# A change to a kernel

A Trainium2 kernel in raw Bass. Each change is traced through the code before it is run; then its result is given, and at the end why.

## The inputs

From the reference program:

~~~python
D_MODEL = 1024
BATCH = 1
SEQ = 512
DEPTH = 2
HEAD_DIM = 64
N_HEADS_A = 8
N_HEADS_B = 8
WIDTH_A = N_HEADS_A * HEAD_DIM
WIDTH_B = N_HEADS_B * HEAD_DIM
DILATED_CONFIGS = ((128, 1), (512, 4), (2048, 16))
SEG = 128
Q_BLOCK = 128
RET_HEADS = 4
RET_QK_DIM = D_MODEL // RET_HEADS
RET_V_DIM = 2 * D_MODEL // RET_HEADS
RET_CHUNK = 128
MLP_HIDDEN = 4 * D_MODEL
RMS_EPS = 1e-6
GN_EPS = 1e-6
EVEN_IN = 3 * WIDTH_A + 3 * WIDTH_B + N_HEADS_B
ODD_IN = 6 * D_MODEL
N_EVEN = (DEPTH + 1) // 2
N_ODD = DEPTH // 2
kernel_name = "hybrid_dilated_fox_retention_trunk"
_drawn_inputs = setup_inputs
def setup_inputs(seed: int = 0) -> dict:
    key = jax.random.key(seed)
    ks = jax.random.split(key, 12)
    f32 = jnp.float32
    out_scale = (2.0 * DEPTH) ** -0.5
    def dense(k, shape, fan_in, scale=1.0):
        return jax.random.normal(k, shape, f32) * (scale * fan_in ** -0.5)
    return {
        "x": jax.random.normal(ks[0], (BATCH, SEQ, D_MODEL), f32),
        "norm_mix_g": 1.0 + 0.02 * jax.random.normal(ks[1], (DEPTH, D_MODEL), f32),
        "norm_ffn_g": 1.0 + 0.02 * jax.random.normal(ks[2], (DEPTH, D_MODEL), f32),
        "even_w_in": dense(ks[3], (N_EVEN, D_MODEL, EVEN_IN), D_MODEL),
        "even_b_f": 2.0 + 0.5 * jax.random.normal(ks[4], (N_EVEN, N_HEADS_B), f32),
        "even_w_out": dense(ks[5], (N_EVEN, WIDTH_A + WIDTH_B, D_MODEL), WIDTH_A + WIDTH_B, out_scale),
        "odd_w_in": dense(ks[6], (N_ODD, D_MODEL, ODD_IN), D_MODEL),
        "odd_w_out": dense(ks[7], (N_ODD, 2 * D_MODEL, D_MODEL), 2 * D_MODEL, out_scale),
        "ffn_w_in": dense(ks[8], (DEPTH, D_MODEL, MLP_HIDDEN), D_MODEL),
        "ffn_w_out": dense(ks[9], (DEPTH, MLP_HIDDEN, D_MODEL), MLP_HIDDEN, out_scale),
        "final_g": 1.0 + 0.02 * jax.random.normal(ks[10], (D_MODEL,), f32),
    }
def setup_inputs(seed=0):
    import zlib
    import numpy as np
    out = dict(_drawn_inputs(seed))
    spreads = {}
    factors = {'norm_mix_g': 3.677, 'norm_ffn_g': 3.289, 'final_g': 2.927}
    for name, (base, spread) in spreads.items():
        noise = np.random.default_rng([zlib.crc32(name.encode()), seed]).standard_normal(out[name].shape)
        drawn = base * np.exp(spread * noise) if base else spread * noise
        out[name] = jnp.asarray(drawn.astype(out[name].dtype))
    for name, factor in factors.items():
        out[name] = (out[name] * factor).astype(out[name].dtype)
    return out
~~~

## The kernel

This version passes the check below. Parts that the changes do not touch are left out, as marked.

~~~python
from contextlib import ExitStack
import numpy as np
import concourse.bass as bass
from concourse import mybir
F32 = mybir.dt.float32
F32R = mybir.dt.float32r
BF16 = mybir.dt.bfloat16
ALU = mybir.AluOpType
ACT = mybir.ActivationFunctionType
P = 128
S = 512
D = 1024
TT = S // P
KT = D // P
HD = 64
# ... lines 16 to 20 left out
CHUNKS = HID // D
# ... lines 22 to 25 left out
PAN_O = 8
PAN_END = PAN_O + 4 * RH
JOB_O = 4 * PAN_O + 1
JOB_END = JOB_O + 20 * RH
AEV_O = 24
LEV_O = 16
DEV_O = 9
DEV_END = DEV_O + 8 * RH
A11, A12, S1, S4, S2, S3, A22 = ("A11", "A12", "S1", "S4", "S2", "S3", "A22")
B11, B21, T1, B22, T2, T3, T4 = ("B11", "B21", "T1", "B22", "T2", "T3", "T4")
# ... lines 36 to 48 stand in the diff
PAIRS = ((0, 1), (2, 3), (0, 2), (1, 3))
MLP_END_ORDER = (2, 3, 0, 1)
# ... lines 51 to 54 left out
    if norm in (0, 2):
# ... lines 56 to 63 left out
def use_done(use, t=1):
# ... lines 65 to 67 left out
def added(g, i, t=1):
    return 14 * g + 2 * i + t + 1
# ... lines 70 to 77 stand in the diff
GATE_JOB = 4
GATE_COLS = 32 + NFOX
# ... lines 80 to 113 left out
OFF = {3: 0, 2: 512, 1: 896, 0: 1152}
# ... lines 115 to 119 left out
def out_order(at, q):
    return (q % 2, q // 2) if isinstance(at, int) else (q // 4, q % 4)
def trunk(nc, x_in, norm_mix_g, norm_ffn_g, even_w_in, even_b_f, even_w_out, odd_w_in, odd_w_out,
# ... lines 123 to 131 left out
    with ExitStack() as ctx:
        def sb(name, shape, dt=F32):
            return ctx.enter_context(nc.sbuf_tensor(name, shape, dt))
        def sem(name):
            return ctx.enter_context(nc.semaphore(name))
# ... lines 137 to 140 left out
        x = sb("x", [P, TT, D])
# ... lines 142 to 148 left out
        x_q = nc.alloc_sbuf_tensor_at("x_q", [P, TT * D], F32R, offset=x_at)
# ... lines 150 to 197 left out
        LOW, HIGH = slice(0, 256), slice(256, 512)
        H_BLOCK = {A11: 0, A12: 1, A22: 3, S1: 4, S4: 5, S2: 6, S3: 7}
        def a_blocks(stage):
            first, second = hf[:, 0:4], hf[:, 4:8]
# ... lines 202 to 210 left out
        def panel_part(s, a, k):
            return w_slots[PAIRS[s][k // 4]][:, a, k % 4, :]
# ... lines 213 to 216 left out
        def residual_part(i, t):
            rows, cols = PRODUCTS[i][4]
            return x[:, 2 * rows + t, 512 * cols:512 * cols + 512]
        def hidden_part(j, b, tokens):
            return hf[:, 4 * j + 2 * b:4 * j + 2 * b + 2, tokens]
        def pair_of(first, b):
            return bank[first + b][:, :].rearrange("p (k n) -> p k n", k=2)
# ... lines 224 to 226 left out
        y_sb = arena[:, 6656:8704].rearrange("p (t n) -> p t n", t=TT)
# ... lines 228 to 232 left out
        bank = [ctx.enter_context(nc.psum_tensor(f"bank{i}", [P, 512], F32)) for i in range(8)]
# ... lines 234 to 236 left out
        job_done = sem("job_done")
        aev = sem("aev")
        lev = sem("lev")
        dev = sem("dev")
        x_landed = [sem(f"x_landed{t}") for t in range(TT)]
# ... lines 242 to 286 left out
        t_made = {v: [sem(f"t_made_{v}_{half}") for half in range(2)] for v in (T1, T2, T3, T4)}
        h_copied = sem("h_copied")
# ... lines 289 to 295 stand in the diff
        s_made = sem("s_made")
        a_hi = sem("a_hi")
# ... lines 298 to 317 left out
        def _(sp):
            def load_x(t):
                sp.dma_start(x[:, t, :], x_tiles[t]).then_inc(x_landed[t], 16)
            def quarter(n, c, srcs):
                if isinstance(n, int) and n == PAN_O:
# ... lines 323 to 331 left out
                elif not (isinstance(n, int) and n == 0):
                    sp.wait_ge(lo_split, 4 * n + c - 3)
                for e, src in enumerate(srcs):
                    dst = raw[:, c, e, :]
                    if len(src.shape) == 3:
                        dst = dst.rearrange("p (w n) -> p w n", w=2)
                    sp.dma_start(dst, src).then_inc(raw_landed[c], 16)
# ... lines 339 to 346 left out
            def e_panel(n):
# ... lines 348 to 350 left out
                if kind == "qk":
# ... lines 352 to 355 left out
            first = e_panel(0)
            quarter(0, 0, first[0:2])
            quarter(0, 1, first[2:4])
            load_x(1)
            for c in range(2, 4):
                quarter(0, c, first[2 * c:2 * c + 2])
            load_x(2)
            load_x(3)
            with nc.allow_non_contiguous_dma(reason="eight biases, one a partition"):
                for dst, src in ((causal, c_causal), (delta, c_delta), (lncount, c_lncount),
                                 (bias_f[:, :], even_b_f.rearrange("a f -> f a"))):
                    sp.dma_start(dst, src).then_inc(const_landed, 16)
# ... lines 368 to 372 left out
            for t in range(TT):
                load_x(t)
            def block_in(stage, name, k, n):
                layer, c = stage // (2 * CHUNKS), stage // 2 % CHUNKS
                tile = 2 if name == "B12" else raw_tile(stage, name)
                for half in range(2):
                    if stage % (2 * CHUNKS) == 0:
                        if tile < 2:
                            sp.wait_ge(lo_split, 4 * ((PAN_O, PAN_END)[layer] - 1) + 2 * tile + half + 1)
                        else:
                            sp.wait_ge(job_done, (JOB_O - 4, JOB_END - 8)[layer])
# ... lines 384 to 398 left out
                    src = w[r0 + 256 * half:r0 + 256 * half + 256, c0:c0 + 512].rearrange("(k p) n -> p k n", p=P)
                    dst = raws[tile][:, 1024 * half:1024 * half + 1024].rearrange("p (k n) -> p k n", k=2)
                    sp.dma_start(dst, src).then_inc(m_landed[2 * tile + half], 16)
# ... lines 402 to 425 left out
            for t in range(TT - 1):
                sp.wait_ge(xn_ready, 16 + t + 1)
                sp.dma_start(out_tiles[token_tile(4, t)], xn_end[:, t % 2, :]).then_inc(out_saved[t % 2], 16)
            for f in range(2):
                half = slice(512 * f, 512 * f + 512)
                sp.wait_ge(xn_ready, 16 + TT + f)
                sp.dma_start(out_tiles[token_tile(4, TT - 1)][:, half], xn_end[:, 1, half]).then_inc(out_saved[1], 16)
# ... lines 433 to 435 left out
        def _(pe):
            def job(parity, stat, mov, slot_waits, kts=KT, first=None):
                for k in range(kts):
                    slot_waits(k)
                    for n, (a, b) in enumerate(PASSES):
                        mm = pe.matmul(bank[parity][:, :] if first is None else bank[parity][0:first, :],
                                       stat(k, a), mov(k, b),
                                       start=(k == 0 and n == 0), stop=(k == kts - 1 and n == 2))
                mm.then_inc(job_done, 1)
# ... lines 445 to 451 left out
            def turn_xn(norm, t):
                pe.wait_ge(xn_ready, 4 * norm + t + 1)
                for b in range(2):
                    if t >= 2:
                        if norm in (1, 3):
                            pe.wait_ge(h_copied, 8 * (norm // 2) + 2 * (t - 2) + b + 1)
                        else:
                            pe.wait_ge(hT_lo, ht_count(norm, t - 2, b))
                    dst = bank[4 + 2 * (t % 2) + b]
                    for k in range(4):
                        mm = pe.transpose(dst[:, P * k:P * k + P],
                                          xn_of(norm)[:, t % 2, P * (4 * b + k):P * (4 * b + k) + P], ident[:, :])
                    mm.then_inc(xnT_done, 1)
            def first_panel():
                for turn, half in enumerate((1, 0)):
                    pe.wait_ge(hT_lo, HT_BASE[2] + 4 * turn + 4)
                    for q in range(4):
                        if turn == 0 and q in (1, 2):
                            turn_xn(2, 1 + q)
                        if turn == 0 and q >= 2:
                            pe.wait_ge(p_added, added(CHUNKS - 1, 6, q - 2))
                        c = 256 * half
                        for k in range(KT):
# ... lines 475 to 481 stand in the diff
                            mm.then_inc(job_done, 1)
            def first_stage(g, i):
# ... lines 484 to 491 stand in the diff
                    else:
# ... lines 493 to 498 stand in the diff
                            pe.wait_ge(dev, 5 if layer == 0 else DEV_END)
# ... lines 500 to 504 left out
                    elif i == 2:
                        if g % CHUNKS:
                            pe.wait_ge(p_added, added(g - 1, 3, b))
# ... lines 508 to 516 stand in the diff
                        for k in range(4):
                            if b == 0 and m == 0 and k % 2 == 0:
                                pe.wait_ge(m_lo, 2 * use + k // 2 + 1)
                            for n, (p, q) in enumerate(PASSES):
                                c = P * (2 * b + m)
                                mm = pe.matmul(bank[first + b][:, 256 * m:256 * m + 256],
# ... lines 523 to 525 left out
                    mm.then_inc(p_done, 1)
            def second_stage(g, i, t):
                first, starts, (dg, before), _, _, _ = PRODUCTS[i]
                use = 14 * g + 7 + i
# ... lines 530 to 536 stand in the diff
                    pe.wait_ge(h_copied, 8 * (g // CHUNKS) + 8)
                if t == 0:
                    pe.wait_ge(a_lo, 7 * g + i + 1)
                for k in range(4):
                    if t == 0 and k % 2 == 0:
                        pe.wait_ge(m_lo, 2 * use + k // 2 + 1)
                    for n, (a, b) in enumerate(PASSES):
                        mm = pe.matmul(bank[first + t][:, :], a_ring[a_slot(g, i)][:, a, k, P * t:P * t + P],
                                       w_slots[use_slot(use)][:, b, k, :],
                                       start=(starts and k == 0 and n == 0), stop=(k == 3 and n == 2), skip_group_check=True)
# ... lines 547 to 555 stand in the diff
                        if g == CHUNKS - 1 and i == 6:
                            if t == 0:
                                pe.wait_ge(p_added, added(g, 3))
                            turn_xn(2, t)
# ... lines 560 to 566 left out
            def scores_unit(h, u):
# ... lines 568 to 571 left out
                if u == 0:
                    pe.wait_ge(lev, e_lev(e_job_of(h // 2, 1)))
# ... lines 574 to 581 left out
                for tb in UNITS[u]:
                    n = P * (tb + 1)
                    tokens = slice(P * tb, P * tb + P)
                    pe.matmul(dst[:, col:col + n], q_stack[:, st, head, tokens], k_stack[:, st, head, 0:n],
                              start=True, stop=False)
                    mm = pe.matmul(dst[:, col:col + n], q_stack[:, st, head, tokens], k_lo[:, st, head, 0:n],
                                   start=False, stop=not fox)
                    if fox:
                        mm = pe.matmul(dst[:, col + n - P:col + n], ident_bf[:, :], causal_bf[:, :],
                                       start=False, stop=True)
                    col += n
                mm.then_inc(score_done, 1)
# ... lines 594 to 596 left out
            def turn_prob(h, u):
# ... lines 598 to 603 left out
                for tb in UNITS[u]:
                    for s in range(tb + 1):
                        mm = pe.transpose(dst[:, col:col + P], prob[:, h % 2, OFF[tb] + P * s:OFF[tb] + P * s + P],
                                          ident[:, :])
                        col += P
                mm.then_inc(ptT_done, 1)
            def gather_values(h):
# ... lines 611 to 613 left out
                for u in range(3):
                    pt_wait(h, u)
                    for tb in UNITS[u]:
                        for s in range(tb + 1):
                            c = P * tb + HD * (h % 2)
                            o = OFF[tb] + P * s
                            mm = pe.matmul(bank[6][:, c:c + HD], probT[:, o:o + P],
                                           v_sb[:, s, HD * (h % 8):HD * (h % 8) + HD],
                                           start=(s == 0), stop=(s == tb))
                mm.then_inc(pv_done, 1)
            def turn_output(pair):
# ... lines 625 to 627 left out
                for t in range(TT):
                    mm = pe.transpose(bank[7][:, P * t:P * t + P], o_sb[:, P * t:P * t + P], ident[:, :])
                mm.then_inc(oT_done, 1)
            def out_part(j, ks):
                n = 6 + (j - e_first_job(6)) // 4
                w, t = (n + 1) % 2, (j - e_first_job(6)) % 4
                for k in ks:
# ... lines 635 to 638 left out
                    for i, (a, b) in enumerate(PASSES):
                        mm = pe.matmul(bank[out_bank(j)][:, :], oT[a][:, k, P * t:P * t + P], panel_part(w, b, k),
                                       start=(k == 0 and i == 0), stop=(k == KT - 1 and i == 2))
                if ks[-1] == KT - 1:
                    mm.then_inc(job_done, 1)
            def e_job_free(j):
# ... lines 645 to 651 left out
                elif p < 25:
                    pe.wait_ge(lev, e_lev(p))
                else:
                    pe.wait_ge(dev, 1 + p - 24)
            def value_part(q, c):
                pe.wait_ge(lo_split, c + 1)
                pe.wait_ge(hT_lo, 2 * q + 1 + c // 2)
                for k in (2 * c, 2 * c + 1):
                    for i, (a, b) in enumerate(PASSES):
                        mm = pe.matmul(bank[e_bank(q)][:, :], hT[a][:, k, P * q:P * q + P], panel_part(1, b, k),
                                       start=(k == 0 and i == 0), stop=(k == KT - 1 and i == 2))
                if c == 3:
                    mm.then_inc(job_done, 1)
# ... lines 665 to 676 left out
            def project(j, k, stat, mov):
                if k == 0:
                    e_job_free(j)
                for i, (a, b) in enumerate(PASSES):
                    mm = pe.matmul(bank[e_bank(j)][:, :], stat(k, a), mov(k, b), start=(k == 0 and i == 0),
                                   stop=(k == KT - 1 and i == 2))
                if k == KT - 1:
                    mm.then_inc(job_done, 1)
            pe.wait_ge(wf_lo, 1)
            e_job_free(GATE_JOB)
            for k in range(KT):
                mm = pe.matmul(bank[GATE_JOB % 2][0:GATE_COLS, :], wf_stack[:, k, :], hT[0][:, k, :],
# ... lines 689 to 693 left out
            mm.then_inc(job_done, 1)
            def k_tile(j, k):
# ... lines 696 to 706 left out
                if E_PANELS[n][0] == "v":
                    project(j, k, lambda k, a: hT[a][:, k, P * q:P * q + P], lambda k, b: panel_part(w, b, k))
                else:
                    c = 256 * (q % 2) + P * (q // 2)
                    project(j, k, lambda k, a: panel_part(w, a, k)[:, c:c + P], lambda k, b: hT[b][:, k, :])
# ... lines 712 to 740 left out
            for j in range(29, 33):
                e_job_free(j)
                out_part(j, range(KT))
                if j in (30, 31):
                    turn_xn(1, j - 30)
            for g in range(CHUNKS):
                mlp(g)
            def r_free(h, stage, q):
                if stage == "qk":
                    if q < 2:
                        pe.wait_ge(aev, AEV_O + 12 * h - 1 + q)
                        pe.wait_ge(dev, DEV_O + 8 * (h - 2) + 7 + q)
# ... lines 753 to 759 stand in the diff
                    else:
                        pe.wait_ge(aev, AEV_O + 12 * h + 7 + q)
                elif q >= 2:
                    pe.wait_ge(dev, DEV_O + 8 * (h - 1) + q - 1)
                elif isinstance(h, int) and h == RH:
# ... lines 765 to 767 left out
            def r_qk(h, n, s):
                for q in range(4):
                    r_free(h, "qk", q)
                    job((JOB_O + q) % 2, lambda k, a: panel_part(s, a, k)[:, P * q:P * q + P], lambda k, b: hT[b][:, k, :],
                        quarter_wait(n) if q == 0 else nowait)
            def r_vg(h, n, s, stage):
                for q in range(4):
                    r_free(h, stage, q)
                    job((JOB_O + q) % 2, lambda k, a: hT[a][:, k, P * q:P * q + P], lambda k, b: panel_part(s, b, k),
                        quarter_wait(n) if q == 0 else nowait)
            def r_scores(h):
                for s in range(4):
                    if s == 0:
                        pe.wait_ge(lev, LEV_O + 8 * h + 4)
# ... lines 782 to 784 left out
                    for k in range(2):
                        for i, (a, b) in enumerate(PASSES):
                            mm = pe.matmul(bank[2 + s % 2][:, 0:n], rq_parts[:, a, 1, k, P * s:P * s + P],
                                           rq_parts[:, b, 0, k, S - n:S],
                                           start=(k == 0 and i == 0), stop=(k == 1 and i == 2))
                    mm.then_inc(rs_done, 1)
            def r_values(h):
                pe.wait_ge(lev, LEV_O + 8 * h + 8)
                for t in range(4):
                    pe.wait_ge(att_ready, 4 * h + t + 1)
                    if not (isinstance(h, int) and h == 0):
                        pe.wait_ge(yT_lo, 4 * h - 3 + t)
                    for s in range(t + 1):
                        o = ATT_OFF[s] + P * (t - s)
                        for i, (a, b) in enumerate(PASSES):
                            mm = pe.matmul(bank[4 + t][:, :], att_parts[:, a, o:o + P], rv_parts[b][:, s, :],
                                           start=(s == 0 and i == 0), stop=(s == t and i == 2))
                    mm.then_inc(ro_done, 1)
            def r_turn(h):
                for k in range(4):
                    for t in range(4):
                        if k == 0:
                            pe.wait_ge(y_ready, 4 * h + t + 1)
                        mm = pe.transpose(bank[4 + k][:, P * t:P * t + P], y_sb[:, t, P * k:P * k + P], ident[:, :])
                    mm.then_inc(yT_done, 1)
            def r_out(h, n, s, at):
                for q in range(8):
# ... lines 812 to 817 left out
                    job((JOB_O + q) % 2, lambda k, a: yT[a][:, k, P * t:P * t + P],
                        lambda k, b: panel_part(s, b, 2 * k + f), waits, kts=4)
                    if isinstance(at, int) and q in (4, 6):
                        turn_xn(3, (q - 4) // 2)
# ... lines 822 to 839 left out
        def _(act):
            def split(n, c, slot, first_job=None):
# ... lines 842 to 844 left out
                nc.scalar.activation(panel_quarter(slot, 0, c), raw[:, c], ACT.Copy).then_inc(hi_split, 1)
            def square_sum(norm, t):
# ... lines 847 to 860 left out
                if norm == 4 and t == TT - 1:
# ... lines 862 to 865 left out
            def half_sum():
                act.wait_ge(p_added, added(2 * CHUNKS - 1, 5))
                act.wait_ge(ss_ready, 16 + TT - 2)
                act.wait_ge(var_ready, 17)
                nc.scalar.activation(junk_end[:, 512:D], x[:, token_tile(4, TT - 1), 512:D], ACT.Square,
                                     accum_out=ssum[:, 0:1]).then_inc(half_square, 1)
            def hT_parts(norm, t):
                for b in range(2):
                    act.wait_ge(xnT_done, 8 * norm + 2 * t + b + 1)
                    c = P * token_tile(norm, t)
                    nc.scalar.activation(hT[0][:, 4 * b:4 * b + 4, c:c + P],
                                         bank[4 + 2 * (t % 2) + b][:, :].rearrange("p (k n) -> p k n", k=4),
                                         ACT.Copy).then_inc(hT_hi, 1)
            def h_parts(norm, t):
                for b in range(2):
                    act.wait_ge(xnT_done, 8 * norm + 2 * t + b + 1)
                    src = bank[4 + 2 * (t % 2) + b][:, :].rearrange("p (k n) -> p k n", k=4)
                    if t < 2 or b == 1:
                        block, c = (b if t < 2 else H_BLOCK[A22]), P * (t % 2)
                        nc.scalar.activation(h_ops[:, block, 0, :, c:c + P], src, ACT.Copy).then_inc(hT_hi, 1)
                    nc.scalar.activation(hf[:, 4 * b:4 * b + 4, P * t:P * t + P], src, ACT.Copy).then_inc(h_copied, 1)
            def h_sum_hi(layer, op):
                act.wait_ge(s_made, sums_of(layer) + (S1, S2, S4, S3).index(op) + 1)
                nc.scalar.activation(h_ops[:, H_BLOCK[op], 0], a_source(0, op), ACT.Copy).then_inc(hs_hi, 1)
            def w_hi(stage, i, half):
                use, value = 7 * stage + i, VALUES[stage % 2][i]
                layer = use // LAYER_USES
                if use % LAYER_USES < W_SLOTS:
                    act.wait_ge(job_done, (JOB_O, JOB_END)[layer] - (4, 8)[layer] * (i == 0))
                else:
                    act.wait_ge(p_done, use_done(use - W_SLOTS))
                tile = raw_tile(stage, value)
                if value in t_made:
                    act.wait_ge(t_made[value][half], 16 * stage + 16)
                else:
                    act.wait_ge(m_landed[2 * tile + half], 16 * stage + 16)
                nc.scalar.activation(w_flat(use_slot(use), 0, half), raws[tile][:, 1024 * half:1024 * half + 1024],
                                     ACT.Copy).then_inc(m_hi, 1)
            def w_hi_both(stage, i):
                w_hi(stage, i, 0)
                w_hi(stage, i, 1)
            def part_copy(g, n, b):
                act.wait_ge(p_done, use_done(14 * g + (0, 2, 3)[n], b))
                if g % CHUNKS:
                    act.wait_ge(a_lo, 7 * g)
                elif n == 0:
# ... lines 912 to 919 stand in the diff
                nc.scalar.activation(block, block, ACT.Relu).then_inc(m_relu, 1)
            def relu_last(g, b):
# ... lines 922 to 928 stand in the diff
                    act.wait_ge(m_relu, 3 * g + n + 1)
                else:
                    act.wait_ge(last_relu, 2 * g + 2)
                nc.scalar.activation(block, block, ACT.Square).then_inc(m_square, 1)
            def operand_hi(g, i):
# ... lines 934 to 942 left out
                nc.scalar.activation(a_ring[a_slot(g, i)][:, 0], a_source(1, op), ACT.Copy).then_inc(a_hi, 1)
            def mlp(g):
# ... lines 945 to 968 stand in the diff
                w_hi_both(stage, 6)
                w_hi_both(stage + 1, 0)
                relu(g, 1)
                square(g, 1)
                relu(g, 2)
                square(g, 2)
                operand_hi(g, 0)
                operand_hi(g, 1)
                w_hi(stage + 1, 1, 0)
                relu_last(g, 0)
                w_hi(stage + 1, 1, 1)
                relu_last(g, 1)
                square(g, 3)
                operand_hi(g, 2)
                w_hi_both(stage + 1, 2)
                for i in range(3, 7):
                    operand_hi(g, i)
                    w_hi_both(stage + 1, i)
                if not last:
                    w_hi_both(stage + 2, 0)
                    w_hi_both(stage + 2, 1)
# ... lines 990 to 1010 left out
            def norm_tiles(norm):
# ... lines 1012 to 1014 left out
                h_parts(norm, 0)
# ... lines 1016 to 1024 stand in the diff
            hT_parts(0, 0)
# ... lines 1026 to 1035 left out
            nc.scalar.activation(wf_stack[:, :, 0:32].rearrange("p k (a n) -> p k a n", a=4),
                                 wf.rearrange("p k (a n) -> p k a n", a=1).to_broadcast([P, KT, 4, NFOX]),
                                 ACT.Copy).then_inc(wf_hi, 1)
# ... lines 1039 to 1047 left out
            def output_hi(pair):
                act.wait_ge(oT_done, pair + 1)
                nc.scalar.activation(oT[0][:, pair, :], bank[7][:, :], ACT.Copy).then_inc(oT_hi, 1)
            def copy_turned(g, u):
                act.wait_ge(ptT_done, 3 * g + u + 1)
                o, n = OFF[UNITS[u][0]], (512, 384, 384)[u]
                nc.scalar.activation(probT[:, o:o + n], bank[4 + (3 * g + u) % 2][:, 0:n],
                                     ACT.Copy).then_inc(pt_s, 1)
# ... lines 1056 to 1063 left out
            for n, (kind, i) in enumerate(E_PANELS):
                for q in range(4):
# ... lines 1066 to 1068 left out
                    elif q < 2:
                        w_hi(0, 0, q)
                    if kind == "v":
# ... lines 1072 to 1076 left out
                        nc.scalar.activation(v_sb[:, q, :], bank[e_bank(j)][:, :], ACT.Copy).then_inc(aev, 1)
                    if kind == "qk":
# ... lines 1079 to 1082 left out
                        st, src = pair % 2, bank[j % 2]
                        for head, own in enumerate(ROWS):
                            if which == 0:
                                last = nc.scalar.activation(q_stack[own, st, head, :], src[own, :], ACT.Copy,
                                                            scale=HD ** -0.5)
                            else:
                                for rows in ROWS:
                                    last = nc.scalar.activation(k_stack[rows, st, head, :], src[own, :], ACT.Copy)
# ... lines 1091 to 1093 left out
                if n == 0:
                    act.wait_ge(job_done, GATE_JOB + 1)
                    nc.scalar.activation(gate[:, 2, :], bank[GATE_JOB % 2][32:GATE_COLS, :], ACT.Copy
# ... lines 1097 to 1106 left out
                mlp(g)
            def r_evac(h, n, s, stage, jobs):
# ... lines 1109 to 1115 stand in the diff
                        dst = (rv_parts[0] if stage == "v" else y_sb)[:, q, :]
                    nc.scalar.activation(dst, src, ACT.Silu if stage == "g" else ACT.Copy).then_inc(aev, 1)
            def r_att_hi(h):
                for s in range(4):
                    o, n = ATT_OFF[s], S - P * s
                    act.wait_ge(att_prod, 4 * h + s + 1)
                    nc.scalar.activation(att_parts[:, 0, o:o + n], att_tmp[:, s % 2, 0:n], ACT.Copy).then_inc(att_hi, 1)
            def r_scale(h):
                for t in range(4):
                    act.wait_ge(gn_r, 4 * h + t + 1)
                    act.wait_ge(y_part, 4 * h + t + 1)
                    nc.scalar.activation(y_sb[:, t, :], y_sb[:, t, :], ACT.Copy,
                                         scale=gn_rstd[:, t:t + 1]).then_inc(y_ready, 1)
            def r_turn(h):
                for k in range(4):
                    act.wait_ge(yT_done, 4 * h + k + 1)
                    nc.scalar.activation(yT[0][:, k, :], bank[4 + k][:, :], ACT.Copy).then_inc(yT_hi, 1)
# ... lines 1133 to 1136 left out
            r_evac(0, PAN_O, 3, "qk", JOB_O)
            r_evac(0, PAN_O + 1, 2, "v", JOB_O + 4)
            r_att_hi(0)
            r_evac(0, PAN_O + 2, 3, "g", JOB_O + 8)
            r_scale(0)
            with act.Fori(1, RH) as h:
                jb = JOB_O - 8 + 20 * h
                r_evac(h, PAN_O - 1 + 4 * h, 2, "qk", jb)
# ... lines 1145 to 1151 left out
            w_hi_both(2 * CHUNKS, 0)
# ... lines 1153 to 1156 left out
        def _(dve):
# ... lines 1158 to 1161 left out
            def variance(norm, t):
                dve.wait_ge(ss_ready, 4 * norm + t + 1)
                if norm == 4 and t == TT - 1:
# ... lines 1165 to 1169 left out
            def normed(norm, t):
# ... lines 1171 to 1177 left out
                halves = 2 if norm == 4 and t == TT - 1 else 1
# ... lines 1179 to 1203 left out
            def w_lo(stage, i, half):
                use = 7 * stage + i
                dve.wait_ge(m_hi, 2 * use + half + 1)
                nc.vector.tensor_tensor(w_flat(use_slot(use), 1, half),
                                        raws[raw_tile(stage, VALUES[stage % 2][i])][:, 1024 * half:1024 * half + 1024],
                                        w_flat(use_slot(use), 0, half).bitcast(F32), ALU.subtract).then_inc(m_lo, 1)
# ... lines 1210 to 1284 left out
            for n, (kind, i) in enumerate(E_PANELS):
                for q in range(4):
# ... lines 1287 to 1289 left out
                    if kind == "qk":
                        pair, which = 2 * i + q // 2, q % 2
                        dve.wait_ge(aev, e_aev(j))
                        st, src = pair % 2, bank[j % 2]
                        for head, own in enumerate(ROWS):
                            if which == 0:
                                last = nc.vector.scalar_tensor_tensor(
                                    out=q_stack[ROWS[1 - head], st, head, :], in0=src[own, :], scalar=HD ** -0.5,
                                    in1=q_stack[own, st, head, :].bitcast(F32), op0=ALU.mult, op1=ALU.subtract)
                            else:
                                last = nc.vector.tensor_tensor(k_lo[own, st, head, :], src[own, :],
                                                               k_stack[own, st, head, :].bitcast(F32), ALU.subtract)
                        last.then_inc(lev, 1)
                    if kind == "out":
# ... lines 1304 to 1308 left out
                        elif q < 2:
                            w_lo(0, 0, q)
# ... lines 1311 to 1316 stand in the diff
                        step(*st)
                if n == 5:
                    for st in TAIL:
                        step(*st)
                if n == 0:
# ... lines 1322 to 1328 left out
                    nc.vector.tensor_scalar(gate[:, 3, :], gate[:, 0, :], 0.0, None, ALU.min).then_inc(gate_min, 1)
                    dve.wait_ge(gate_min, 1)
# ... lines 1331 to 1338 stand in the diff
                if which == S1:
                    nc.vector.tensor_tensor(s_tmp, a["21"], a["22"], ALU.subtract).then_inc(s_made, 1)
# ... lines 1341 to 1356 left out
            def h_sum_lo(layer, op):
                dve.wait_ge(hs_hi, 4 * layer + (S1, S4, S2, S3).index(op) + 1)
# ... lines 1359 to 1367 stand in the diff
            def hidden_operand_sum(g, which):
                if which == S1:
# ... lines 1370 to 1386 left out
            def add_product(g, i, t):
                dg, before = PRODUCTS[i][3]
# ... lines 1389 to 1392 left out
                product = bank[PRODUCTS[i][0] + t][:, :]
                if PRODUCTS[i][5]:
# ... lines 1395 to 1397 left out
            def w_lo_both(stage, i):
                w_lo(stage, i, 0)
                w_lo(stage, i, 1)
            def mlp(g):
# ... lines 1402 to 1424 stand in the diff
                hidden_sum(g, 1, 1)
                w_lo_both(stage + 1, 0)
                hidden_sum(g, 2, 0)
                hidden_sum(g, 2, 1)
# ... lines 1429 to 1432 left out
                w_lo_both(stage + 1, 1)
# ... lines 1434 to 1436 left out
                w_lo_both(stage + 1, 2)
# ... lines 1438 to 1440 left out
                w_lo_both(stage + 1, 3)
# ... lines 1442 to 1444 left out
                w_lo_both(stage + 1, 4)
# ... lines 1446 to 1448 left out
                w_lo_both(stage + 1, 5)
# ... lines 1450 to 1453 left out
                w_lo_both(stage + 1, 6)
                add_product(g, 4, 1)
                if not last:
                    w_lo(stage + 2, 0, 0)
                    add_product(g, 5, 0)
                    w_lo(stage + 2, 0, 1)
                    add_product(g, 5, 1)
                    w_lo_both(stage + 2, 1)
# ... lines 1462 to 1494 left out
                for c in range(4):
                    split(n + 1, c, 5 - s)
# ... lines 1497 to 1503 stand in the diff
                        hi, lo = (rv_parts[a][:, q, :] for a in range(2))
                    dve.wait_ge(aev, AEV_O + 12 * h + (0 if stage == "qk" else 4) + q + 1)
                    nc.vector.tensor_tensor(lo, src[:, :], hi.bitcast(F32), ALU.subtract).then_inc(lev, 1)
            def r_decay(h, table_row):
                def product(s):
                    n = S - P * s
                    if s == 0 and isinstance(h, int):
# ... lines 1511 to 1557 left out
            def r_out(n, s, jobs, norm=None):
                for q in range(8):
                    f, t = out_order(norm, q)
                    residual((JOB_O + q) % 2, f, t, jobs + q + 1)
                    if q % 2 == 0 and norm is None:
                        split(n + 1, q // 2, 5 - s)
                    elif q in (0, 2):
                        w_lo(2 * CHUNKS, 0, q // 2)
# ... lines 1566 to 1576 stand in the diff
            r_lo(0, PAN_O + 1, 2, "v")
            r_decay(0, lambda n: decay[:, 0, 0:n])
            r_split(PAN_O + 2, 3)
            r_norm(0)
            with dve.Fori(1, RH) as h:
                jb = JOB_O - 8 + 20 * h
                r_lo(h, PAN_O - 1 + 4 * h, 2, "qk")
# ... lines 1584 to 1590 left out
            r_out(PAN_O + 15, 2, JOB_O + 72, norm=3)
# ... lines 1592 to 1594 left out
        def _(pool):
# ... lines 1596 to 1603 left out
            def inv_std(norm, tiles=range(TT)):
# ... lines 1605 to 1633 left out
            def add_tile(stage, value, half, dst, src):
                part = slice(1024 * half, 1024 * half + 1024)
                pool.dma_start(raws[dst][:, part], raws[src][:, part], accum_op=ALU.add).then_inc(t_made[value][half], 16)
# ... lines 1637 to 1654 left out
            def weight_sums(layer):
                norm, first = 2 * layer + 1, 2 * CHUNKS * layer
# ... lines 1657 to 1713 left out
~~~

## The check

Each version is built for the chip and then run in the instruction-level simulator with its race detector on. The run must end, and the outputs must be finite and agree with the reference within bounds. A version can fail by a data race, a semaphore race, a deadlock, NaN or inf, wrong values, a read of memory that it has not written, or a refusal by the build. The simulator fills memory that was never written with NaN and refuses most reads of bytes that still belong to an earlier tile.

## Change 1, to the kernel above

~~~diff
--- before.py
+++ after.py
@@ -36,13 +36,13 @@
 FIRST = ((A11, B11), (A12, B21), (S1, T1), (S4, B22), (S2, T2), (S3, T3), (A22, T4))
 SECOND = ((A11, B11), (S1, T1), (A12, B21), (S4, B22), (S2, T2), (S3, T3), (A22, T4))
 VALUES = (tuple(b for _, b in FIRST), tuple(b for _, b in SECOND))
-PRODUCTS = ((2, True, (-1, 6), (-1, 2), (1, 0), False),
+PRODUCTS = ((0, True, (-1, 6), (-1, 2), (1, 0), False),
             (4, True, (-1, 3), (-1, 5), (0, 1), False),
             (6, True, (-1, 2), (0, 0), (1, 0), False),
             (4, False, (0, 1), (-1, 4), (1, 1), False),
-            (2, False, (0, 0), (0, 3), (1, 1), True),
-            (2, False, (0, 4), (0, 1), (0, 1), True),
-            (2, False, (0, 5), (-1, 6), (0, 0), False))
+            (0, False, (0, 0), (0, 3), (1, 1), True),
+            (0, False, (0, 4), (0, 1), (0, 1), True),
+            (0, False, (0, 5), (-1, 6), (0, 0), False))
 LAYER_USES = 14 * CHUNKS
 W_SLOTS = 3
 A_SLOTS = 3
@@ -70,8 +70,7 @@
 def raw_tile(stage, value):
     third, fourth = (1, 3) if stage % 2 == 0 else (3, 1)
     return {B11: 0, T1: 0, T2: 0, B21: third, T4: third, T3: 2, B22: fourth}[value]
-def first_x(g):
-    return 2 if g % CHUNKS == 0 else 0
+FIRST_X, FIRST_Z, FIRST_Y = 2, 0, 4
 def sums_of(layer):
     return 4 * (CHUNKS + 1) * layer
 E_PANELS = [("v", 0), ("qk", 0), ("qk", 1), ("qk", 2), ("v", 1), ("qk", 3), ("out", 0), ("out", 1)]
@@ -289,7 +288,7 @@
         hs_hi = sem("hs_hi")
         hs_lo = sem("hs_lo")
         h_summed = sem("h_summed")
-        part_copied = sem("part_copied")
+        part_copied = [sem(f"part_copied{n}") for n in range(3)]
         m_relu = sem("m_relu")
         last_relu = sem("last_relu")
         m_square = sem("m_square")
@@ -475,7 +474,7 @@
                             if turn == 0 and q == 0 and k % 2 == 0:
                                 pe.wait_ge(lo_split, 4 * PAN_O + k // 2 + 1)
                             for i, (a, b) in enumerate(PASSES):
-                                mm = pe.matmul(bank[q][:, c:c + 256], panel_part(3, a, k)[:, P * q:P * q + P],
+                                mm = pe.matmul(bank[(q + 2) % 4][:, c:c + 256], panel_part(3, a, k)[:, P * q:P * q + P],
                                                hT[b][:, k, c:c + 256],
                                                start=(k == 0 and i == 0), stop=(k == KT - 1 and i == 2))
                         if turn == 1:
@@ -484,8 +483,7 @@
                 layer, use = g // CHUNKS, 14 * g + i
                 norm = 2 * layer + 1
                 op, value = FIRST[i]
-                x_bank, z_bank = first_x(g), 2 - first_x(g)
-                first = (x_bank, z_bank, 4, 4, x_bank, x_bank, x_bank)[i]
+                first = (FIRST_X, FIRST_Z, FIRST_Y, FIRST_Y, FIRST_X, FIRST_X, FIRST_X)[i]
                 if g % CHUNKS == 0:
                     if op in (S1, S4, S2, S3):
                         pe.wait_ge(hs_lo, 4 * layer + (S1, S4, S2, S3).index(op) + 1)
@@ -493,6 +491,9 @@
                         pe.wait_ge(hT_lo, ht_count(norm, *{A11: (1, 0), A12: (1, 1), A22: (3, 1)}[op]))
                 for b in range(2):
                     if i == 0:
+                        if g % CHUNKS == 0 and b == 1:
+                            turn_xn(norm, 2)
+                            turn_xn(norm, 3)
                         if g % CHUNKS:
                             pe.wait_ge(last_relu, 2 * (g - 1) + b + 1)
                         else:
@@ -508,9 +509,9 @@
                         else:
                             pe.wait_ge(h_copied, 8 * layer + 6)
                     elif i == 3:
-                        pe.wait_ge(part_copied, 6 * g + 2 + b + 1)
+                        pe.wait_ge(part_copied[1], 2 * g + b + 1)
                     elif i == 4:
-                        pe.wait_ge(part_copied, 6 * g + b + 1)
+                        pe.wait_ge(part_copied[0], 2 * g + b + 1)
                     else:
                         pe.wait_ge(h_summed, 6 * g + 2 * (i - 4) + b + 1)
                     for m in range(2):
@@ -530,7 +531,7 @@
                 if g % CHUNKS or dg == 0:
                     pe.wait_ge(p_added, added(g + dg, before, t))
                 elif i == 0:
-                    pe.wait_ge(last_relu, 2 * g + t + 1)
+                    pe.wait_ge(h_summed, 6 * g + t + 1)
                 elif i == 1:
                     pe.wait_ge(h_summed, 6 * g + 4)
                 else:
@@ -547,9 +548,6 @@
                 mm.then_inc(p_done, 1)
             def mlp(g):
                 for i in range(7):
-                    if g % CHUNKS == 0 and i == 1:
-                        turn_xn(2 * (g // CHUNKS) + 1, 2)
-                        turn_xn(2 * (g // CHUNKS) + 1, 3)
                     first_stage(g, i)
                 for i in range(7):
                     for t in range(2):
@@ -753,7 +751,7 @@
                     else:
                         pe.wait_ge(lev, LEV_O + 8 * h + q - 1)
                 elif stage == "v":
-                    pe.wait_ge(lev, LEV_O + 8 * h + 3 + q)
+                    pe.wait_ge(lev, LEV_O + 8 * h + (4 if isinstance(h, int) else 3 + q))
                 elif stage == "g":
                     if q < 2:
                         pe.wait_ge(lev, LEV_O + 8 * h + 7 + q)
@@ -912,8 +910,8 @@
                     act.wait_ge(s_made, sums_of(g // CHUNKS) + 4)
                 elif n == 2:
                     act.wait_ge(hs_lo, 4 * (g // CHUNKS) + 2)
-                first, (j, tokens) = (first_x(g), 4, 4)[n], ((0, LOW), (1, HIGH), (1, LOW))[n]
-                nc.scalar.activation(hidden_part(j, b, tokens), pair_of(first, b), ACT.Copy).then_inc(part_copied, 1)
+                first, (j, tokens) = (FIRST_X, FIRST_Y, FIRST_Y)[n], ((0, LOW), (1, HIGH), (1, LOW))[n]
+                nc.scalar.activation(hidden_part(j, b, tokens), pair_of(first, b), ACT.Copy).then_inc(part_copied[n], 1)
             def relu(g, n):
                 block = a_blocks(1)[("22", "21", "11")[n]]
                 act.wait_ge(h_summed, 6 * g + 2 * n + 2)
@@ -922,7 +920,7 @@
                 act.wait_ge(p_done, use_done(14 * g + 6, b))
                 if g % CHUNKS == 0:
                     act.wait_ge(hs_lo, 4 * (g // CHUNKS) + 4)
-                nc.scalar.activation(hidden_part(0, b, HIGH), pair_of(first_x(g), b), ACT.Relu).then_inc(last_relu, 1)
+                nc.scalar.activation(hidden_part(0, b, HIGH), pair_of(FIRST_X, b), ACT.Relu).then_inc(last_relu, 1)
             def square(g, n):
                 block = a_blocks(1)[("22", "21", "11", "12")[n]]
                 if n < 3:
@@ -945,24 +943,28 @@
                 stage, last = 2 * g, g % CHUNKS == CHUNKS - 1
                 if g % CHUNKS == 0:
                     h_sum_hi(g // CHUNKS, S1)
-                    w_hi_both(stage, 2)
+                    w_hi_both(stage, 3)
                     h_sum_hi(g // CHUNKS, S4)
+                    part_copy(g, 1, 0)
                     h_sum_hi(g // CHUNKS, S2)
-                    w_hi_both(stage, 3)
+                    part_copy(g, 1, 1)
+                    w_hi_both(stage, 4)
                     h_sum_hi(g // CHUNKS, S3)
                     part_copy(g, 0, 0)
                     part_copy(g, 0, 1)
+                    relu(g, 0)
+                    square(g, 0)
                 else:
                     w_hi_both(stage, 2)
                     part_copy(g, 0, 0)
                     part_copy(g, 0, 1)
                     w_hi_both(stage, 3)
-                w_hi(stage, 4, 0)
-                relu(g, 0)
-                w_hi(stage, 4, 1)
-                part_copy(g, 1, 0)
-                square(g, 0)
-                part_copy(g, 1, 1)
+                    w_hi(stage, 4, 0)
+                    relu(g, 0)
+                    w_hi(stage, 4, 1)
+                    part_copy(g, 1, 0)
+                    square(g, 0)
+                    part_copy(g, 1, 1)
                 w_hi_both(stage, 5)
                 part_copy(g, 2, 0)
                 part_copy(g, 2, 1)
@@ -1016,9 +1018,10 @@
                 square_sum(norm, 2)
                 h_parts(norm, 1)
                 square_sum(norm, 3)
-                w_hi(stage, 1, 0)
+                w_hi_both(stage, 1)
+                w_hi(stage, 2, 0)
                 h_parts(norm, 2)
-                w_hi(stage, 1, 1)
+                w_hi(stage, 2, 1)
                 h_parts(norm, 3)
             square_sum(0, 0)
             split(0, 0, 1)
@@ -1109,7 +1112,7 @@
                 for q in range(4):
                     split(n + 1, q, 5 - s, jobs if q == 0 else None)
                     act.wait_ge(job_done, jobs + q + 1)
-                    src = bank[q if isinstance(h, int) and stage == "qk" else (JOB_O + q) % 2][:, :]
+                    src = bank[(q + 2) % 4 if isinstance(h, int) and stage == "qk" else (JOB_O + q) % 2][:, :]
                     if stage == "qk":
                         dst = rq_parts[:, 0, q // 2, q % 2, :]
                     else:
@@ -1311,6 +1314,9 @@
                     if kind == "out" and i == 1:
                         variance(1, q)
                         normed(1, q)
+                        if q == TT - 1:
+                            w_lo(0, 1, 0)
+                            w_lo(0, 1, 1)
                         if q >= 1:
                             h_parts(1, q - 1)
                     for st in STEPS.get(j, []):
@@ -1331,8 +1337,6 @@
                     dve.wait_ge(gate_ln, 1)
                     nc.vector.tensor_tensor_scan(negc, gate[:, 1, :], gate[:, 3, :], 0.0, ALU.add,
                                                  ALU.subtract).then_inc(negc_ready, 1)
-            w_lo(0, 1, 0)
-            w_lo(0, 1, 1)
             h_parts(1, TT - 1)
             def operand_sum(stage, count, which):
                 a = a_blocks(stage)
@@ -1359,9 +1363,9 @@
                 nc.vector.tensor_tensor(h_ops[:, H_BLOCK[op], 1], a_source(0, op), h_ops[:, H_BLOCK[op], 0].bitcast(F32),
                                         ALU.subtract).then_inc(hs_lo, 1)
             def hidden_sum(g, n, b):
-                other = (2 - first_x(g), first_x(g), first_x(g))[n]
+                other = (FIRST_Z, FIRST_X, FIRST_X)[n]
                 j, tokens = ((0, LOW), (1, LOW), (1, HIGH))[n]
-                dve.wait_ge(part_copied, 6 * g + (0, 4, 2)[n] + b + 1)
+                dve.wait_ge(part_copied[(0, 2, 1)[n]], 2 * g + b + 1)
                 dve.wait_ge(p_done, use_done(14 * g + (1, 4, 5)[n], b))
                 v = hidden_part(j, b, tokens)
                 nc.vector.tensor_tensor(v, v, pair_of(other, b), ALU.add if n == 0 else ALU.subtract).then_inc(h_summed, 1)
@@ -1402,23 +1406,27 @@
                 stage, last, layer = 2 * g, g % CHUNKS == CHUNKS - 1, g // CHUNKS
                 if g % CHUNKS == 0:
                     h_sum(layer, S1)
+                    w_lo_both(stage, 2)
                     h_sum_lo(layer, S1)
-                    w_lo_both(stage, 2)
                     h_sum(layer, S2)
                     h_sum(layer, S4)
+                    w_lo(stage, 3, 0)
                     h_sum_lo(layer, S4)
+                    w_lo(stage, 3, 1)
                     h_sum_lo(layer, S2)
                     h_sum(layer, S3)
-                    w_lo_both(stage, 3)
+                    w_lo_both(stage, 4)
                     h_sum_lo(layer, S3)
+                    hidden_sum(g, 0, 0)
+                    hidden_sum(g, 0, 1)
                 else:
                     add_product(g - 1, 6, 0)
                     add_product(g - 1, 6, 1)
                     w_lo_both(stage, 2)
                     w_lo_both(stage, 3)
-                hidden_sum(g, 0, 0)
-                hidden_sum(g, 0, 1)
-                w_lo_both(stage, 4)
+                    hidden_sum(g, 0, 0)
+                    hidden_sum(g, 0, 1)
+                    w_lo_both(stage, 4)
                 w_lo_both(stage, 5)
                 w_lo_both(stage, 6)
                 hidden_sum(g, 1, 0)
@@ -1497,7 +1505,7 @@
             def r_lo(h, n, s, stage):
                 for q in range(4):
                     split(n + 1, q, 5 - s)
-                    src = bank[q if isinstance(h, int) and stage == "qk" else (JOB_O + q) % 2]
+                    src = bank[(q + 2) % 4 if isinstance(h, int) and stage == "qk" else (JOB_O + q) % 2]
                     if stage == "qk":
                         hi, lo = (rq_parts[:, a, q // 2, q % 2, :] for a in range(2))
                     else:
@@ -1566,11 +1574,12 @@
                     if norm is not None and f == 1:
                         variance(norm, t)
                         normed(norm, t)
+                        if t == TT - 1:
+                            w_lo(2 * CHUNKS, 1, 0)
+                            w_lo(2 * CHUNKS, 1, 1)
                         if t >= 1:
                             h_parts(norm, t - 1)
                 if norm is not None:
-                    w_lo(2 * CHUNKS, 1, 0)
-                    w_lo(2 * CHUNKS, 1, 1)
                     h_parts(norm, TT - 1)
             dve.wait_ge(decay_landed, 16)
             r_lo(0, PAN_O, 3, "qk")
~~~

### Trace

1. Hunks in the diff's order.
 - PRODUCTS: second-stage bank 2 becomes 0.
 - `first_x(g)` becomes FIRST_X, FIRST_Z, FIRST_Y = 2, 0, 4.
 - `part_copied` becomes three semaphores.
 - `first_panel` writes `bank[(q + 2) % 4]`.
 - `first_stage`: fixed banks, `turn_xn(norm, 2)` and `turn_xn(norm, 3)` move into i = 0, b = 1; waits use `part_copied[1]` and `[0]`.
 - `second_stage`, i = 0: the wait on `last_relu` becomes one on `h_summed`. `mlp` on PE loses its turn block.
 - `r_free`, stage "v": wait count is 4 for an int h, else 3+q.
 - ACT: `part_copy`, `relu_last`, the `mlp` order, `norm_tiles`, `r_evac` banks.
 - DVE: `w_lo(0, 1, ·)` moves earlier, `hidden_sum`, the `mlp` order, `r_lo` banks, and `w_lo` in `r_out`.

2. PRODUCTS and FIRST_*. The first stage has X in banks 2,3, Z in 0,1, Y in 4,5. The second stage uses 0,1, then 4,5, then 6,7. Does product 0 overwrite Z early? In chunk 0 of a layer PE waits `h_summed, 6 * g + t + 1`. `hidden_sum(g, 0, t)` gives exactly that count after reading `bank[0 + t]`. In later chunks the chain is `a_lo` after `a_hi` after the squares after `relu(g, 2)`, which waits `h_summed, 6 * g + 2 * n + 2` = 6g+6. Both orderings cover Z's reader.

3. X for g = 1: i = 0 waits `last_relu, 2 * (g - 1) + b + 1`, and `relu_last(0, b)` is the last reader of `bank[2 + b]`. Closed. Z for g = 1 lands in bank 0 after product 6 of g = 0. The wait for i = 1 is in lines 500 to 504, left out; the old Z bank there was 2, also product 6's old bank, so the relation between Z and product 6 is unchanged. Nothing printed contradicts it.

4. `part_copied`. Each semaphore receives two increments per chunk, b = 0 then 1, all from ACT. Waits of `2 * g + b + 1` match. `hidden_sum` indexes (0, 2, 1) for n = 0, 1, 2: LOW of j = 0, LOW of j = 1, HIGH of j = 1, the same regions that `part_copy` writes. Closed.

5. Does the early `part_copy(g, 1, ·)` overwrite a live source? It writes `hidden_part(1, b, HIGH)`, the A22 block of hf. The printed S1 reads `a["22"]`. ACT has already run `h_sum_hi(S1)`, which waited for S1 through `s_made`. The other sums are in lines 1341 to 1356, left out; the waits on n = 0 (`s_made` +4) and n = 2 (`hs_lo` +2) guard the A11 and A12 blocks. No printed line reads A22 later.

6. `turn_xn` in i = 0. For t = 2 and 3 it writes banks 4 to 7, while i = 0 uses banks 2 and 3. It waits `h_copied` 1 to 4, tiles 0 and 1, which ACT copies before. Is there a cycle? PE's b = 0 part needs `hT_lo` of tile 1 and m_lo 1, 2. DVE supplies both by q = 2 of the last out panel: `h_parts(1, 1)` and `w_lo(0, 0, q)`. No cycle shows.

7. `norm_tiles` and the moved `w_lo`. DVE at q = 3 does normed(1, 3), then waits m_hi 3 and 4 from `w_hi_both(stage, 1)`. ACT reaches that after `h_parts(norm, 1)` and `square_sum(norm, 3)`, neither of which needs those lo parts. `w_hi(stage, 2, 0)` waits for T1 from Pool, whose waits are left out. The printed inputs of T1 do not point to a later DVE action. m_hi comes in use order 0, 1, 2, then 3, 4, 5, 6; m_lo likewise.

8. The chunk-0 order on ACT and DVE. ACT: S1 hi, w 3 (p_done of use 0), S4 hi, part 1 b = 0 (i = 2), S2 hi, part 1 b = 1, w 4, S3 hi, part 0. PE's i = 2 needs hs_lo 1, which follows S1 hi and `w_lo_both(stage, 2)`. PE's i = 3 needs hs_lo 2 and m_lo 7, 8, which need only use 0's completion. PE's i = 4 needs `part_copied[0]`, which needs S3 made; S3 does not need i = 4. No loop closes. The hs_hi order S1, S4, S2, S3 matches its index.

9. `first_panel`. q = 0, 1, 2, 3 go to banks 2, 3, 0, 1. For q >= 2 PE waits `added(CHUNKS - 1, 6, q - 2)`, product 6 in banks 0 and 1: matched. Banks 2 and 3 were last read by `relu_last`, which precedes the operands PE has already waited for. ACT and DVE read the same `(q + 2) % 4`. Closed.

10. `r_free`, stage "v", h = 0. The job bank is `(JOB_O + q) % 2` with JOB_O = 4 * 8 + 1 = 33, so q = 0, 1, 2, 3 write banks 1, 0, 1, 0. Banks 1 and 0 now hold qk results q = 3 and q = 2. A wait of LEV_O + 4 = 20 means all four qk lo parts are done (LEV_O = 16, four increments). So q = 0 and q = 1 are safe; the old 3+q gave 19 at q = 0, one short for the new banks, which explains the edit.

11. What of q = 2 and q = 3? The expression is `(4 if isinstance(h, int) else 3 + q)`. For h = 0 every q waits 20. At q = 2 the old line waited 21, the first v lo part; at q = 3 it waited 22. The new q = 2 job writes bank 1 with `start=(k == 0 and n == 0)`, while v's q = 0 result in bank 1 is still to be read by two engines. ACT reads it in `nc.scalar.activation(dst, src, ...)` after `job_done, jobs + q + 1`, and DVE in `nc.vector.tensor_tensor(lo, src[:, :], ...)` after aev. These reads follow job q = 0, but nothing makes PE's job q = 2 follow them.

12. Does another wait cover it? `r_vg` calls `r_free` and then `job` with `quarter_wait(n) if q == 0 else nowait`; `job` itself adds only slot_waits. So between q = 0 and q = 2 PE meets only `lev >= 20`, already satisfied. Is h an int here? ACT and DVE call `r_evac(0, PAN_O + 1, 2, "v", ...)` and `r_lo(0, PAN_O + 1, 2, "v")` outside the Fori. PE's call is left out, but `r_free` itself tests `isinstance(h, int)`, and the int case of "qk" goes through `first_panel`; head 0 is that case. q = 3 has the same gap on bank 0.

13. The Trainium skill's PSUM page says that engines touching one bank and quadrant at once are not arbitrated and must be guarded by semaphores; here the bytes are the same too. This is an unordered write after read, and a detector that follows ordering finds it whatever the timing. If the overlap happens, v is also wrong.

14. Remaining: for a register h, 3+q is kept with qk in alternating banks, so q = 0 waits for qk q = 2 in bank 1 and q = 2 waits for v q = 0. Correct. `w_lo(2 * CHUNKS, 1, ·)` at t = 3 of `r_out` follows the last residual, and ACT's `w_hi` waits JOB_END; closed.

15. Weighing: the MLP reordering shows no printed fault, with some Pool and PE waits unseen. The constant 4 for q = 2, 3 of the first retention head drops the evacuation waits for banks 1 and 0, on every schedule. The forecast is a data race in PSUM between PE's v jobs and the ACT and DVE reads.

Verdict before the run: it fails with a data race (chance of passing: 5 in 100).

### Result

The version failed with a data race.

~~~text
PsumBankConflict: PSUM bank conflict (core 0): PE WRITE(bank1) and the earlier Activation READ(bank1) both use PSUM bank 1, partitions 0-31, and nothing orders them: the earlier instruction is Activation instruction #440 and engine PE is only synchronized with Activation instructions through #438.
Prior Instruction I-9490 : ACT Activation wait:S[job_done]>=38 out=[dt.float32r@arena_r_set+4096:[[8192, 128], [1, 512]]] in=[dt.float32@bank1_set:[[512, 128], [1, 512]], 0, 1, 0] func=ActivationFunctionType.Copy  update:S[aev]++1
Current Instruction I-5132 :  PE Matmult wait:S[lev]>=20 out=[dt.float32@bank1_set:[[512, 128], [1, 512]]] in=[dt.float32r@w0_set:[[4096, 128], [1, 512]], dt.float32r@hT_hi_set+256:[[4096, 128], [1, 128]]] start_tensor_calc=True stop_tensor_calc=False tile_size=(128, 128) tile_position=(0, 0) 
~~~

## Trying a fix

Steps 11 and 12 found it. The read's `job_done` >= 38 is `JOB_O + 4` = 37 plus 1, ACT's copy of v at q = 0; the write's `lev` >= 20 with `hT_hi` at 256 is PE's q = 2 job on `bank1`. The repair owes q = 2 and 3 counts 21 and 22, keeping 20 at q = 0.

~~~diff
--- before.py
+++ after.py
@@ -752,5 +752,5 @@
                         pe.wait_ge(lev, LEV_O + 8 * h + q - 1)
                 elif stage == "v":
-                    pe.wait_ge(lev, LEV_O + 8 * h + (4 if isinstance(h, int) else 3 + q))
+                    pe.wait_ge(lev, LEV_O + 8 * h + (max(4, 3 + q) if isinstance(h, int) else 3 + q))
                 elif stage == "g":
                     if q < 2:
~~~

For head 0 the counts become 20, 20, 21, 22. The last two follow DVE's reads of v q = 0 in bank 1 and q = 1 in bank 0, and those reads follow ACT's through `aev`. Both increments depend only on jobs already issued, so no new cycle arises. Stage "g" already waits 7 + q for the next pair. The remaining risk is a second fault in the later retention or MLP code, behind left-out waits. Chance of passing: 88 in 100.

The patched version passed the check.

The run confirms the counts 20, 20, 21, 22: the patched version passed, though it was not run on a chip. The patch cures the fault. It gives up only the freedom of q = 2 and 3 to start before v's first two results are read, which the kernel before the change did not have either. The bank moves and the reordering stay. Stage "g" needed no mending.

## Why change 1 failed

The rule is in the message and in the Trainium skill's PSUM page: engines on one bank and quadrant are not arbitrated and need semaphores. Before the change `3 + q` protected these lines: its counts for q = 2 and 3 came after the v lo subtractions of q = 0 and 1, each of which waits for ACT's copy through `aev`.

On a chip. An overlap raises an error and mostly gives wrong reads, and v could be overwritten before it is copied. Not run on a chip.

The trace in hindsight. The forecast was right, for the right cause. Steps 11 and 12 decided it, and both hold.

Steps 3, 5, 7 and 12 leaned on left-out lines: the wait for i = 1, the other operand sums, Pool's waits, and PE's call for head 0. The message settles the last, since the write with `lev>=20` restarts bank 1. The patched version passed, so the check finds no fault in the MLP reordering those doubts concern.

To carry over. When a change moves an earlier stage to other PSUM banks and a wait count is raised to match, recompute that count for every trip of the loop: a constant that suits the first trips can drop the later trips' wait on the loop's own earlier readers.
